# A change to a kernel

A Trainium2 kernel in raw Bass. Each change is traced through the code before it is run; then its result is given, and at the end why.

## The inputs

From the reference program:

~~~python
D_MODEL = 1024
BATCH = 1
SEQ = 1024
DEPTH = 2
DEC_BATCH = 8
DEC_SEQ = 16
PAST_LEN = 256
CHUNK = 64
META = 16
N_HEADS = 16
HEAD_DIM = 64
N_KV_A = 2
WINDOW = 128
WIN_CHUNKS = WINDOW // CHUNK
N_KV_B = 1
N_IDX_HEADS = 8
IDX_DIM = 64
TOPK_MAX = 256
Q_BLOCK = 128
D_FF = 2816
CONV_W = 3
NUM_BUCKETS = 32
MAX_DISTANCE = 128
EPS = 1e-6
N_A = (DEPTH + 1) // 2
N_B = DEPTH // 2
QKV_A = (N_HEADS + 2 * N_KV_A) * HEAD_DIM
QKV_B = (N_HEADS + 2 * N_KV_B) * HEAD_DIM
IN_B = QKV_B + N_IDX_HEADS * IDX_DIM + IDX_DIM + N_IDX_HEADS
SPLIT_B = (N_HEADS * HEAD_DIM, (N_HEADS + N_KV_B) * HEAD_DIM, QKV_B,
           QKV_B + N_IDX_HEADS * IDX_DIM, QKV_B + N_IDX_HEADS * IDX_DIM + IDX_DIM)
kernel_name = "hybrid_swa_sink_dsa_convffn_stream_step"
_drawn_inputs = setup_inputs
def setup_inputs(seed: int = 0) -> dict:
    key = jax.random.key(seed)
    ks = jax.random.split(key, 32)
    f32 = jnp.float32
    nbuf = min(WINDOW, PAST_LEN)
    def nrm(k, shape, scale=1.0):
        return jax.random.normal(k, shape, f32) * scale
    return {
        "x_prompt": nrm(ks[0], (BATCH, SEQ, D_MODEL)),
        "x_sample": nrm(ks[1], (DEC_BATCH, DEC_SEQ, D_MODEL)),
        "cache_meta_k_a": nrm(ks[2], (N_A, DEC_BATCH, META, N_KV_A, HEAD_DIM)),
        "cache_meta_v_a": nrm(ks[3], (N_A, DEC_BATCH, META, N_KV_A, HEAD_DIM)),
        "cache_win_k_a": nrm(ks[4], (N_A, DEC_BATCH, nbuf, N_KV_A, HEAD_DIM)),
        "cache_win_v_a": nrm(ks[5], (N_A, DEC_BATCH, nbuf, N_KV_A, HEAD_DIM)),
        "cache_meta_k_b": nrm(ks[6], (N_B, DEC_BATCH, META, N_KV_B, HEAD_DIM)),
        "cache_meta_v_b": nrm(ks[7], (N_B, DEC_BATCH, META, N_KV_B, HEAD_DIM)),
        "cache_k_b": nrm(ks[8], (N_B, DEC_BATCH, PAST_LEN, N_KV_B, HEAD_DIM)),
        "cache_v_b": nrm(ks[9], (N_B, DEC_BATCH, PAST_LEN, N_KV_B, HEAD_DIM)),
        "cache_kidx_b": nrm(ks[10], (N_B, DEC_BATCH, PAST_LEN, IDX_DIM)),
        "state_conv": nrm(ks[11], (DEPTH, DEC_BATCH, CONV_W - 1, D_FF)),
        "meta_tokens": nrm(ks[12], (META, D_MODEL)),
        "rpe_table": nrm(ks[13], (NUM_BUCKETS, N_HEADS), 0.5),
        "g_attn": 1.0 + nrm(ks[14], (DEPTH, D_MODEL), 0.01),
        "g_ffn": 1.0 + nrm(ks[15], (DEPTH, D_MODEL), 0.01),
        "g_final": 1.0 + nrm(ks[16], (D_MODEL,), 0.01),
        "w_qkv_a": nrm(ks[17], (N_A, D_MODEL, QKV_A), D_MODEL ** -0.5),
        "sinks_a": nrm(ks[18], (N_A, N_HEADS), 0.5),
        "w_o_a": nrm(ks[19], (N_A, N_HEADS * HEAD_DIM, D_MODEL), (N_HEADS * HEAD_DIM) ** -0.5),
        "w_in_b": nrm(ks[20], (N_B, D_MODEL, IN_B), D_MODEL ** -0.5),
        "w_o_b": nrm(ks[21], (N_B, N_HEADS * HEAD_DIM, D_MODEL), (N_HEADS * HEAD_DIM) ** -0.5),
        "w_gate": nrm(ks[22], (DEPTH, D_MODEL, D_FF), D_MODEL ** -0.5),
        "w_up": nrm(ks[23], (DEPTH, D_MODEL, D_FF), D_MODEL ** -0.5),
        "conv_w": nrm(ks[24], (DEPTH, CONV_W, D_FF), CONV_W ** -0.5),
        "conv_b": nrm(ks[25], (DEPTH, D_FF), 0.01),
        "w_down": nrm(ks[26], (DEPTH, D_FF, D_MODEL), D_FF ** -0.5),
    }
def setup_inputs(seed=0):
    import zlib
    import numpy as np
    out = dict(_drawn_inputs(seed))
    spreads = {}
    factors = {'g_attn': 2.943, 'g_ffn': 2.876, 'g_final': 5.714, 'sinks_a': 7.798, 'conv_b': 3.336}
    for name, (base, spread) in spreads.items():
        noise = np.random.default_rng([zlib.crc32(name.encode()), seed]).standard_normal(out[name].shape)
        drawn = base * np.exp(spread * noise) if base else spread * noise
        out[name] = __import__('jax').numpy.asarray(drawn.astype(out[name].dtype))
    for name, factor in factors.items():
        out[name] = (out[name] * factor).astype(out[name].dtype)
    return out
~~~

## The kernel

This version passes the check below. Parts that the changes do not touch are left out, as marked.

~~~python
from contextlib import ExitStack
import numpy as np
import concourse.bass as bass
from concourse import mybir
F32 = mybir.dt.float32
F32R = mybir.dt.float32r
I32 = mybir.dt.int32
I16 = mybir.dt.int16
U16 = mybir.dt.uint16
BF16 = mybir.dt.bfloat16
ALU = mybir.AluOpType
ACT = mybir.ActivationFunctionType
P = 128
D_MODEL = 1024
SEQ = 1024
META = 16
DEC_BATCH = 8
DEC_SEQ = 16
PAST = 256
# ... lines 20 to 22 left out
HD = 64
KV_A = 2
IDX_HEADS = 8
# ... lines 26 to 33 left out
KT = D_MODEL // P
FT = D_FF // P
SAMPLE = DEC_BATCH * DEC_SEQ
MAIN = META + SEQ
T = MAIN + SAMPLE + 2
NCH = 3
# ... lines 40 to 77 left out
def build(nc, a, out):
    with ExitStack() as ctx:
        def sem(name):
            return ctx.enter_context(nc.semaphore(name))
# ... lines 82 to 102 left out
        ident = sb("ident", [P, P])
# ... lines 104 to 128 left out
        hreg = region(
# ... lines 130 to 154 left out
        assert 4 * (8 * 544 + 12 * 128 + 3 * 548 + 9 * 128 + 512) < FULL
        assert 4 * (16 * 256 + 4 * CW + 2 * XBW) <= FULL
        XH, XL = x12["xh"], x12["xl"]
        first = XL[:, :, META + 512:META + 512 + 288].bitcast(F32)
        x3 = region(
            FULL,
            [("q", [P, KT, T], F32)],
            [("crow", [20, 2, D_FF], F32), ("grow", [5, D_MODEL], F32), ("tab", [BUCKETS, HEADS], F32),
# ... lines 163 to 170 stand in the diff
            4 * (3 * T + 1024) + 96,
            [("ga", [P, GA], F32), ("ac", [P, GA], F32), ("gb", [P, T], F32)],
            [("sq0", [P, T], F32), ("sq1", [P, T], F32), ("acc", [P, T], F32)],
            [("skip_t0", [P, T], F32), ("skip_t1", [P, T], F32), ("skip_t2", [P, T], F32), ("brow", [HEADS, FLEN], F32)],
            [("kt0", [P, T], F32), ("kt1", [P, T], F32), ("vf", [P, T], F32),
             ("kts_a", [P, 2, 160], F32), ("sbias_a", [P, 2, 160], F32)],
            [("skip_k", [P, 2 * T], F32), ("pta_v", [P, 2, 512], F32)],
            [("sbias_b", [P, 2, 288], F32), ("ptb_x", [P, 512], F32), ("skip_p1", [P, T - 1088], F32), ("skip_kt", [P, T], F32),
             ("xb2", [P, XBW], F32)],
            [("kit", [P, T], F32), ("kt2", [P, T], F32), ("ki_old", [P, 4, 2, P], F32),
             ("ki_spare", [P, T - 1024], F32), ("rl1", [P, 1024], F32)],
            [("skip_k0", [P, T], F32), ("kit2", [P, T], F32)],
# ... lines 183 to 185 left out
        with ExitStack() as st:
            far = [psum(f"ps_far{i}", [P, 1024], st) for i in range(2)]
            near = psum("ps_near", [P, 512], st)
            po = psum("ps_out", [P, 512], st)
        with ExitStack() as st:
            ps = [psum(f"ps_gemm{i}", [P, NCH, 512], st) for i in range(2)]
        psum("ps_region", [P, 6 * 512])
        tb = [psum(f"ps_tr{i}", [P, 512]) for i in range(2)]
# ... lines 194 to 198 left out
        pe_tr = sem("pe_transposed")
        tr_out = [sem("tr_out_dve"), sem("tr_out_act")]
# ... lines 201 to 204 left out
        evac = [sem("gemm_out0"), sem("gemm_out1")]
# ... lines 206 to 226 left out
        for kind, c0, n in proj_a:
# ... lines 228 to 231 left out
        C_FFA = len(chunks)
        C_PB = C_FFA + 3 * FT
# ... lines 234 to 236 left out
        for i, (kind, c0, n) in enumerate(proj_b):
# ... lines 238 to 242 left out
        J_FFA = J_WOA + KT
        J_PB = J_FFA + 12 * (FT // 2)
# ... lines 245 to 269 left out
        def cols(t):
            return slice(META + P * t, META + P * (t + 1))
        def scols(b):
            return slice(MAIN + DEC_SEQ * b, MAIN + DEC_SEQ * (b + 1))
# ... lines 274 to 284 left out
        G_KI = G_CTX_A + 6
        G_KIS = G_KI + 2
# ... lines 287 to 452 left out
        def score_counts():
            got, count = [[], []], 0
            for layer in range(2):
                for i in range(NU):
                    t = UNITS[i]["t"]
                    two = layer and t is not None and 3 <= t < 6
                    got[layer].append((count + 1, count + (2 if two else 1)))
                    count = got[layer][-1][1]
            return got
# ... lines 462 to 468 stand in the diff
        kth_in = sem("kth_in")
        ix_raw = sem("index_products_done")
# ... lines 471 to 476 stand in the diff
        cand_new = sem("candidate_ready")
        act_cnt = sem("act_counts_done")
        p_scaled = sem("projections_scaled")
# ... lines 480 to 535 left out
        def residual(dve, j, m, i=None):
            wait_at(dve, mm_done, j + 1, 12, i)
            dve.tensor_tensor(c3(h[:, m, :]), c3(h[:, m, :]), pse(j), ALU.add).then_inc(evac[j % 2], 1)
        def ffn_act(act, copy, l, j0):
            def tile(F, u, i, jd):
# ... lines 541 to 546 left out
                copy(x3["gu_hi"][:, u, :], x4["gb"][:]).then_inc(guh_done, 1)
# ... lines 548 to 553 left out
        def ffn_dve(dve, l, j0):
# ... lines 555 to 587 left out
            def gate(F, u, j, i):
# ... lines 589 to 592 left out
            def up(F, u, j, i):
                wait_at(dve, gul_done, F, 2, i)
                wait_at(dve, mm_done, j + 1, 12, i)
                dve.tensor_tensor(c3(gb[:]), pse(j), c3(R[:]), ALU.mult).then_inc(evac[j % 2], 1)
                wait_at(dve, evac[j % 2], j // 2 + 1, 6, i)
# ... lines 598 to 602 left out
                dve.tensor_tensor(gv, gv, acs, ALU.mult).then_inc(prod_done, 1)
# ... lines 604 to 627 left out
        def take_ctx(eng, copy, g0, who):
            for gi in range(6):
# ... lines 630 to 633 left out
                eng.wait_ge(pe_tr, g + 1)
                copy(x3["ctx_rows"][:, 4 * gi * P:4 * gi * P + n], tb[g % 2][0:18, 0:n]).then_inc(tr_out[g % 2], 1)
        IX = [(i, t, p) for i in range(IDX_HEADS // 2) for t in range(2, QT) for p in range(2)]
        NIX = len(IX)
        IXC = []
# ... lines 639 to 645 left out
        NIXC = len(IXC)
        half, half_c = NIX // 2, NIXC // 2
# ... lines 648 to 659 left out
        def low_kept(c):
# ... lines 661 to 664 left out
            if c < 6:
                o = 1024 * (5 - c)
                return x4["ki_old"][:].rearrange("p b a n -> p (b a n)").bitcast(U16)[:, o:o + n]
# ... lines 668 to 673 left out
        def tile_masks(t):
            return SRCH_OPS + 1 + max(n for n, (c, _) in enumerate(MASK_STEPS) if c == t - 2)
        STREAM_MASKS = SRCH_OPS + 7
# ... lines 677 to 683 stand in the diff
            return hreg["scm"][:, sc_off[t]:sc_off[t] + width_b(t)]
        block = ctx.enter_context(nc.Block())
        @block.sync
        def _(sp):
# ... lines 688 to 695 left out
            def load_ffn(l, c0):
                gate, up = a["w_gate"][l], a["w_up"][l]
# ... lines 698 to 715 left out
            def store_ctx(l, g0):
                sp.wait_ge(tr_out[0], (g0 + 7) // 2)
                sp.wait_ge(tr_out[1], (g0 + 6) // 2)
# ... lines 719 to 721 left out
            sp.dma_start(ident[:], a["c_ident"]).then_inc(ident_in, 16)
            sp.dma_start(x3["grow"][0:2], a["g_attn"]).then_inc(gains_in, 16)
            sp.dma_start(x3["grow"][2:4], a["g_ffn"]).then_inc(gains_in, 16)
            sp.dma_start(x3["grow"][4:5], a["g_final"].rearrange("(a d) -> a d", a=1)).then_inc(gains_in, 16)
# ... lines 726 to 731 left out
            for l in range(2):
                sp.dma_start(x3["crow"][0:16, l, :], a["state_conv"][l].rearrange("b w f -> (b w) f")).then_inc(const_in, 16)
                sp.dma_start(x3["crow"][16:19, l, :], a["conv_w"][l]).then_inc(const_in, 16)
                sp.dma_start(x3["crow"][19:20, l, :], a["conv_b"][l:l + 1]).then_inc(const_in, 16)
            sp.dma_start(x3["tab"][:], a["rpe_table"]).then_inc(const_in, 16)
            sp.dma_start(x3["bsel"][:], a["c_bucket"]).then_inc(const_in, 16)
# ... lines 738 to 751 left out
            sp.wait_ge(tr_out[1], 12)
            sp.dma_start(bias_dram.rearrange("h p f -> h p f"), x4["brow"][:].unsqueeze(1).to_broadcast([HEADS, P, FLEN])).then_inc(bias_out, 16)
            j = J_PA
            sp.wait_ge(evac[j % 2], j // 2 + 1)
# ... lines 756 to 779 left out
            sp.wait_ge(tr_out[0], (G_KV_A + 3) // 2 + (G_KV_A + 3) % 2)
            sp.wait_ge(tr_out[1], (G_KV_A + 4) // 2)
# ... lines 782 to 812 left out
            sp.dma_start(wk[:, 0:keep, :], ck[:, DEC_SEQ:, :]).then_inc(stores, 16)
            sp.dma_start(wv[:, 0:keep, :], cv[:, DEC_SEQ:, :]).then_inc(stores, 16)
# ... lines 815 to 824 left out
            for c in range(C_PB, C_PB + 3):
                load_w(c)
            store_ctx(0, G_CTX_A)
            for par in range(2):
                sp.wait_ge(evac[par], (J_PB - par + 1) // 2)
            sp.dma_start(park_dram, h[:].rearrange("p k n -> p (k n)")).then_inc(parked, 16)
            sp.wait_ge(const_in, 16 * N_CONST)
            sp.wait_ge(s_srow, 2)
            sp.dma_start(kth_c[:], a["c_kth"]).then_inc(kth_in, 16)
            sp.wait_ge(ctx_out, 32)
# ... lines 835 to 847 stand in the diff
            sp.wait_ge(evac[J_PB % 2], J_PB // 2 + 1)
            sp.dma_start(x4["kit2"][64:128, :], x4["kit"][0:64, :]).then_inc(ki_dup, 16)
            for par in range(2):
                g = G_KI + par
                sp.wait_ge(tr_out[g % 2], g // 2 + 1)
            kitok = hreg["kitok"]
            sp.dma_start(wi_dram, kitok[:, 8, HD:HD + IDX_HEADS]).then_inc(wi_out, 16)
# ... lines 855 to 857 left out
            for p in range(2):
                for h2 in range(IDX_HEADS // 2):
                    r0 = 64 * p + 16 * h2
                    sp.dma_start(x3["wi_rows"][r0:r0 + 16, :], bass.AP(
                        tensor=wi_dram.tensor, offset=2 * h2 + p, ap=[[IDX_HEADS, 16], [16 * IDX_HEADS, DEC_BATCH]]),
# ... lines 863 to 871 stand in the diff
                    for c0, n, o in ((256, 16, 127 + 128), (128, 128, 127)):
                        sp.dma_start(x4["sbias_b"][16 * h2:16 * h2 + 16, p, c0:c0 + n], bass.AP(
                            tensor=bias_dram.tensor, offset=(2 * h2 + p) * S + o, ap=[[FLEN - 1, 16], [1, n]])).then_inc(sbb_in, 16)
            for c in range(C_PB + 8, C_PB + 12):
                load_w(c)
            sp.wait_ge(pe_tr, G_KV_B + 3)
            sp.dma_start(x4["kt2"][64:128, :], x4["kt2"][0:64, :]).then_inc(kb_dup, 16)
            for g in range(G_KV_B + 1, G_KV_B + 3):
                sp.wait_ge(tr_out[g % 2], g // 2 + 1)
            kvtok = hreg["kvtok"]
            for kv, (ip, im, isam) in enumerate(((6, 9, 14), (7, 10, 15))):
                d = slice(HD * kv, HD * (kv + 1))
# ... lines 884 to 886 left out
            def load_stream(b):
# ... lines 888 to 896 left out
                for h2 in range(8):
                    sp.dma_start(hreg["mask_s"][16 * h2:16 * h2 + 16, :],
                                 hreg["sc_s"][16 * b:16 * b + 16, 0:272]).then_inc(mask_in, 16)
# ... lines 900 to 918 left out
            for c in range(C_WOB + 3, C_FFB):
                if c == C_WOB + 5:
                    sp.wait_ge(p_mul, 2 * NU)
                    for m in range(KT):
                        sp.dma_start(h[:, m, :], park_dram[:, m * T:(m + 1) * T]).then_inc(back[m], 16)
# ... lines 924 to 929 left out
            for tt in range(9):
                for g in (G_FIN + 2 * tt, G_FIN + 2 * tt + 1):
                    sp.wait_ge(tr_out[g % 2], g // 2 + 1)
# ... lines 933 to 937 left out
        def _(pool):
# ... lines 939 to 1007 left out
            def add_stream_masks(i):
# ... lines 1009 to 1011 left out
                if b >= 0:
                    pool.wait_ge(mask_in, 16 * 8 * (b + 1))
                    pool.wait_ge(p_red, RED[1][STREAM_AT[b - 1]]["end"])
                    pool.tensor_tensor(rreg["comb_s"][:, :, 0:272], x4["sbias_b"][:, :, 0:272],
                                       hreg["mask_s"][:].unsqueeze(1).to_broadcast([P, 2, 272]), ALU.add).then_inc(p_comb, 1)
                else:
                    pool.tensor_copy(rreg["comb_s"][:, :, 256:272], x4["sbias_b"][:, :, 256:272]).then_inc(p_comb, 1)
            def add_masks(i):
# ... lines 1020 to 1038 left out
                pool.tensor_tensor(dst, bias, mask.unsqueeze(1).to_broadcast([P, 2, mask.shape[1]]), ALU.add).then_inc(p_comb, 1)
# ... lines 1040 to 1046 left out
            for par in range(2):
                pool.wait_ge(evac[par], (J_WOA - par + 1) // 2)
# ... lines 1049 to 1058 left out
            def scale_rows(i):
                j = J_PB + i
                pool.wait_ge(evac[j % 2], j // 2 + 1)
                dst = x4["kt2"][:] if i == 5 else q[:, i - 6, :]
                pool.tensor_tensor(dst, dst, R[:], ALU.mult).then_inc(p_scaled, 1)
            def set_masks_b():
# ... lines 1065 to 1067 left out
                pool.wait_ge(ix_sum, DEC_BATCH)
                m01 = hreg["m01"]
                pool.memset(m01[:], 0.0).then_inc(masks, 1)
                for c in range(6):
                    pool.memset(hreg["scm"][:, sc_off[c + 2]:sc_off[c + 2] + META], 0.0).then_inc(masks, 1)
                pool.wait_ge(masks, 1)
                pool.memset(m01[0:64, 80:144], BIG).then_inc(masks, 1)
                pool.memset(m01[0:64, 144 + 208:416], BIG).then_inc(masks, 1)
                pool.memset(x4["sbias_b"][:, :, 0:P], 0.0).then_inc(zb, 1)
                pool.memset(hreg["sb_vc"][0:96, :], 0.0).then_inc(sv_zero, 1)
            for i, (kind, c0, n) in enumerate(proj_b):
# ... lines 1079 to 1084 stand in the diff
                    set_masks_b()
            for i in range(len(proj_b) - 2, len(proj_b)):
                split(C_WOB + i - len(proj_b) + 2)
# ... lines 1088 to 1111 left out
            add_squares(4)
        @block.tensor
        def _(pe):
# ... lines 1115 to 1121 stand in the diff
                wh, wl = whi[c % 3], wlo[c % 3]
                for k in range(KT):
                    if gate is not None:
                        pe.wait_ge(xl_done, gate + k + 1)
                    for w, x in ((wh, x_hi), (wh, x_lo), (wl, x_hi)):
# ... lines 1127 to 1132 stand in the diff
                pe.wait_ge(tr_out[0], (g + 1) // 2)
                pe.wait_ge(tr_out[1], g // 2)
                for i in range(NCH):
                    if i == 2:
                        pe.wait_ge(ss_out, 3 * m + 1)
                    pe.matmul(tb[i % 2][:, 0:CH], mean_w[:], x4["acc"][:, i * CH:(i + 1) * CH],
                              start=True, stop=True).then_inc(ss_done, 1)
            def ffn(c0, j0, m, gu0, g_ctx):
                guh, gul = x3["gu_hi"], x3["gu_lo"]
                gemm(c0, j0, XH, XL, gate=8 * m)
# ... lines 1143 to 1145 left out
                def job(c, j, i, n_it):
                    pe.wait_ge(w_split, c + 1 + 6 * i)
                    pe.nop(nofuse=True)
                    pe.wait_ge(evac[j % 2], j // 2 + 6 * i)
# ... lines 1150 to 1157 left out
                def down(c, j, i, f_done):
# ... lines 1159 to 1162 left out
                    for m_ in range(KT):
                        pe.wait_ge(evac[(j + m_) % 2], (j + m_) // 2 + 6 * i)
# ... lines 1165 to 1182 left out
            def ctx_transposes(l, g0):
                pe.wait_ge(conv_step, 3 * FT * (l + 1))
                for gi in range(6):
# ... lines 1186 to 1188 left out
                    mm.then_inc(pe_tr, 1)
# ... lines 1190 to 1193 left out
            def prompt(layer, lead, scores, keys, values, meta_values):
# ... lines 1195 to 1211 left out
                def products(g):
# ... lines 1213 to 1221 left out
                    bank, slot = out_bank(layer, i), pt_slot(layer, g["v"])
# ... lines 1223 to 1307 left out
            pe.wait_ge(evac[j % 2], j // 2 + 1)
            for gi in range(2):
# ... lines 1310 to 1313 left out
                mm.then_inc(pe_tr, 1)
# ... lines 1315 to 1317 left out
            pe.transpose(tb[g % 2][:, P:2 * P], x4["vf"][:, MAIN:MAIN + SAMPLE], ident[:]).then_inc(pe_tr, 1)
# ... lines 1319 to 1323 left out
            mm.then_inc(pe_tr, 1)
# ... lines 1325 to 1336 left out
            def scores_a(i):
# ... lines 1338 to 1346 left out
                lhs = [q[HD * r:HD * (r + 1), pr, cols(t)] for r in range(2)]
# ... lines 1348 to 1367 left out
            for par in range(2):
                pe.wait_ge(evac[par], (J_WOA - par + 1) // 2)
            pe.wait_ge(tr_out[0], (G_END_A + 1) // 2)
            pe.wait_ge(tr_out[1], G_END_A // 2)
# ... lines 1372 to 1378 left out
            for m_ in range(KT):
                gemm(C_WOA + m_, J_WOA + m_, OH, XL)
            ffn(C_FFA, J_FFA, 1, 0, G_CTX_A)
            gemm(C_PB, J_PB, XH, XL, HD + IDX_HEADS, gate=16)
            square_sum(2, G_KI)
            gemm(C_PB + 1, J_PB + 1, XH, XL)
            pe.wait_ge(ss_out, 9)
            pe.wait_ge(evac[J_PB % 2], J_PB // 2 + 1)
            for par in range(2):
                g = G_KI + par
                tr_free(g)
                for i, tt in enumerate((range(0, 5), range(5, 9))[par]):
# ... lines 1391 to 1447 stand in the diff
            gemm(C_PB + 7, J_PB + 7, XH, XL)
            pe.wait_ge(p_scaled, 1)
            for gi in range(3):
                if gi == 2:
                    gemm(C_PB + 8, J_PB + 8, XH, XL)
                g = G_KV_B + gi
                tr_free(g)
                if gi:
                    pe.wait_ge(tr_out[(g - 1) % 2], (g - 1) // 2 + 1)
# ... lines 1457 to 1460 left out
                mm.then_inc(pe_tr, 1)
# ... lines 1462 to 1471 left out
            def stream_scores_b(i, b, o):
                pe.wait_ge(p_q, DEC_BATCH + 1 + b + 2)
# ... lines 1474 to 1476 left out
                for p in range(2):
                    r = slice(HD * p, HD * (p + 1))
                    lhs, x = hreg["qs_b"][r, :], far[p]
# ... lines 1480 to 1486 left out
            def scores_b(i):
# ... lines 1488 to 1494 left out
                lhs = [q[HD * r:HD * (r + 1), pr, cols(t)] for r in range(2)]
# ... lines 1496 to 1531 left out
            for par in range(2):
                pe.wait_ge(evac[par], (J_WOB - par + 1) // 2)
            pe.wait_ge(tr_out[0], (G_END_B + 1) // 2)
            pe.wait_ge(tr_out[1], G_END_B // 2)
# ... lines 1536 to 1562 left out
        def take_rows(eng, copy, g):
            eng.wait_ge(pe_tr, g + 1)
            bank = tb[g % 2]
# ... lines 1566 to 1579 left out
            copy(dst, src).then_inc(tr_out[g % 2], 1)
        def take_pair_probs(eng, copy, layer, g):
            j, bank, w = g["j"], tb[g["j"] % 2], g["w"]
            eng.wait_ge(p_tr, j + 1)
            if g["keys"] is not None:
# ... lines 1585 to 1588 left out
                copy(dst, bank[:, 0:w]).then_inc(p_ev[j % 2], 1)
# ... lines 1590 to 1596 left out
            copy(pt_slot(layer, v)[:, 0:w], bank[:, 0:w]).then_inc(p_ev[j % 2], 1)
        def take_kv_a(eng, copy, g):
            eng.wait_ge(pe_tr, g + 1)
            i = g - G_KV_A
            bank = tb[g % 2]
# ... lines 1602 to 1609 left out
            ins.then_inc(tr_out[g % 2], 1)
        @block.scalar
        def _(act):
            def copy(dst, src, scale=1.0):
                return act.activation(dst, src, ACT.Copy, scale=scale)
            def norm(m, j_prev):
                if m == 1:
                    act.wait_ge(stores, 16 * 22)
                for k in range(KT):
                    if m:
                        j = j_prev - KT + k
                        act.wait_ge(evac[j % 2], j // 2 + 1)
                    if m < 4:
                        copy(XH[:, k, :], h[:, k, :], gT[:, k, NORM_G[m]:NORM_G[m] + 1]).then_inc(xh_done, 1)
# ... lines 1624 to 1627 left out
                for i in range(NCH if m < 4 else 0):
                    act.wait_ge(ss_done, 3 * m + i + 1)
                    act.activation(R[:, i * CH:(i + 1) * CH], tb[i % 2][:, 0:CH], ACT.Sqrt, bias=eps[:, 0:1]).then_inc(ss_out, 1)
            def prompt(layer):
# ... lines 1632 to 1635 left out
                def probs(i, r):
                    act.wait_ge(p_red, RED[layer][i]["near", r])
# ... lines 1638 to 1653 left out
            act.wait_ge(tr_out[0], (G_X + 1) // 2)
            act.wait_ge(tr_out[1], G_X // 2)
            act.wait_ge(dve_setup, 3)
            norm(0, 0)
            for g in range(G_X, G_LOAD):
                take_rows(act, copy, g)
            act.wait_ge(mm_done, J_WOA)
            for g in range(G_KV_A, G_END_A):
                if g % 2:
                    take_kv_a(act, copy, g)
            prompt(0)
            norm(1, J_FFA)
            ffn_act(act, copy, 0, J_FFA)
# ... lines 1667 to 1701 stand in the diff
                    x = view(c)
                    if k == 2:
                        act.wait_ge(act_cnt, 3 * n_before + 1)
                    out_ = x4["rl1"][:].bitcast(BF16)[:, 1024 * (k % 2):1024 * (k % 2) + x.shape[1]]
                    act.activation(out_, x, ACT.Sign, bias=candm[:, c:c + 1], scale=-1.0,
                                   accum_out=cnt[:, c:c + 1]).then_inc(act_cnt, 1)
            def take_projection(i):
                j = J_PB + i
                act.wait_ge(mm_done, j + 1)
                if i == 5:
                    copy(c3(x4["kt2"][:]), pse(j)).then_inc(evac[j % 2], 1)
                else:
                    copy(c3(q[:, i - 6, :]), pse(j), -HD ** -0.5).then_inc(evac[j % 2], 1)
            def take_kv_b(g):
                act.wait_ge(pe_tr, g + 1)
                k = 4 * (g - G_KV_B)
                m = min(4, 10 - k)
                copy(hreg["kvtok"][:, k:k + m, :], tb[1][:, 0:P * m].rearrange("p (k n) -> p k n", k=m)).then_inc(tr_out[g % 2], 1)
            act.wait_ge(ix_sum, DEC_BATCH)
# ... lines 1721 to 1736 left out
            act.activation(rs_f[:], far[0][:, 0:9], ACT.Sqrt, bias=eps[:, 0:1]).then_inc(rs_out, 1)
        @block.vector
        def _(dve):
            def copy(dst, src):
                return dve.tensor_copy(dst, src)
            def low_part(m, k):
                dve.wait_ge(xh_done, 8 * m + k + 1)
                g = gT[:, k, NORM_G[m]:NORM_G[m] + 1]
                dve.scalar_tensor_tensor(XL[:, k, :], h[:, k, :], g, XH[:, k, :].bitcast(F32),
                                         ALU.mult, ALU.subtract).then_inc(xl_done, 1)
# ... lines 1747 to 1773 left out
            def prompt(layer, reduce_far, reduce_near, between):
                def finish(i):
# ... lines 1776 to 1781 left out
                    dve.tensor_tensor(rreg["o_scaled"][:, i % 2, :], out_bank(layer, i)[:, 0:P],
                                      pt_slot(layer, g["v"])[:, P * k:P * (k + 1)], ALU.mult).then_inc(p_mul, 1)
# ... lines 1784 to 1813 left out
            dve.memset(h[:, :, T - 2:T], 0.0).then_inc(dve_setup, 1)
# ... lines 1815 to 1824 left out
            for i, (kind, c0, _) in enumerate(proj_a):
# ... lines 1826 to 1835 left out
                ins.then_inc(evac[j % 2], 1)
            dve.wait_ge(mm_done, J_WOA)
            for par in range(2):
                dve.wait_ge(evac[par], (J_WOA - par + 1) // 2)
# ... lines 1840 to 1846 left out
            dve.memset(OH[:, :, T - 2:T].bitcast(F32), 0.0).then_inc(pad_done, 1)
# ... lines 1848 to 1878 left out
            add_and_norm(2, J_PB - KT)
            dve.wait_ge(sq_done, 24)
            dve.wait_ge(mm_done, J_PB + 1)
            dve.tensor_tensor(c3(x4["kit"][0:72, :]), pse(J_PB)[0:72], c3(R[0:72, :]), ALU.mult).then_inc(evac[J_PB % 2], 1)
            dve.wait_ge(parked, 16)
            dve.wait_ge(ctx_out, 32)
            def take_qi(i):
                j = J_PB + 1 + i
# ... lines 1887 to 1893 stand in the diff
                dve.tensor_tensor(c3(dst[:]), pse(j), c3(R[:]), ALU.mult).then_inc(evac[j % 2], 1)
            take_qi(0)
            kitok = hreg["kitok"]
            for par in range(2):
                g = G_KI + par
                dve.wait_ge(pe_tr, g + 1)
                n = (5, 4)[par]
                src = tb[g % 2][:, 0:72 * n].rearrange("p (k c) -> p k c", k=n)
                dve.tensor_copy(kitok[:, 5 * par:5 * par + n, 0:HD], src[:, :, 0:HD])
                dve.tensor_scalar(kitok[:, 5 * par:5 * par + n, HD:], src[:, :, HD:], wi_scale, None, ALU.mult).then_inc(tr_out[g % 2], 1)
            take_qi(1)
            def add_scores(n):
                i, t, p = IX[n]
                hd = 2 * i + p
                dst = search_cols(t - 2)
                dve.wait_ge(ix_relu, relu_done(n))
                w = kitok[:, t, HD + hd:HD + hd + 1]
                src = rl(n)[:, 0:P * (t + 1)]
                if hd == 0:
                    dve.tensor_scalar(dst, src, w, None, ALU.mult).then_inc(ix_acc, 1)
                else:
                    dve.wait_ge(ix_acc, n if p else n - 2 * (QT - 2) + 2)
# ... lines 1916 to 1933 stand in the diff
                return small[:, o:o + n]
            sign, pred, tmp, need, bv = F(0), F(35), F(43), F(50), F(57, 6)
            kk, above, bits_made = tb[0][:, 0:7], tb[0][:, 8:15], F(21)
# ... lines 1937 to 1939 left out
                ins.then_inc(srch, 1)
                step[0] += 1
                dve.wait_ge(srch, step[0])
            inadm = [search_cols(c)[0:64, P * (c + 2) + 64:P * (c + 3)] for c in range(6)]
# ... lines 1944 to 1950 stand in the diff
                    x = view(c)
                    if n_before or k >= 2:
                        wait_at(dve, cnt_done, 4 * n_before + k - 1, 4 * per, i)
# ... lines 1954 to 1980 left out
            def bits(view, kind, top, rounds, unroll):
# ... lines 1982 to 1986 left out
                with dve.Fori(0, rounds) as i:
                    for j in range(unroll):
# ... lines 1989 to 1993 left out
                        dve.scalar_tensor_tensor(candm, pred, bv[:, j:j + 1], above, ALU.mult, ALU.add).then_inc(cand_new, 1)
                    wait_at(dve, cand_new, CAND[kind] + unroll, unroll, i)
                    dve.scalar_tensor_tensor(bv, bv, 2.0 ** -unroll, bv, ALU.mult, ALU.bypass).then_inc(srch, 1)
# ... lines 1997 to 2020 left out
            def mask_step(c, k, made):
# ... lines 2022 to 2026 left out
                if k == 0:
                    dve.tensor_scalar(x, x, sign[:, c:c + 1], None, ALU.mult).then_inc(srch, 1)
# ... lines 2029 to 2044 left out
            def reduce_far_b(i, r):
                t = UNITS[i]["t"]
                F = far_keys(t)
# ... lines 2048 to 2126 left out
~~~

## The check

Each version is built for the chip and then run in the instruction-level simulator with its race detector on. The run must end, and the outputs must be finite and agree with the reference within bounds. A version can fail by a data race, a semaphore race, a deadlock, NaN or inf, wrong values, a read of memory that it has not written, or a refusal by the build. The simulator fills memory that was never written with NaN and refuses most reads of bytes that still belong to an earlier tile.

## Change 1, to the kernel above

~~~diff
--- before.py
+++ after.py
@@ -163,8 +163,10 @@
              ("bsel", [BUCKETS, FLEN], F32)],
             [("oh", [P, KT, T], F32R)],
             [("gu_hi", [P, 2, T], F32R), ("gu_lo", [P, 2, T], F32R), ("ctx_rows", [18, D_FF], F32)],
-            [("skip_q", [P, 6, T], F32), ("qis", [P, DEC_BATCH, IDX_HEADS // 2, DEC_SEQ], F32),
-             ("to_stream", [P, DEC_BATCH, P], F32), ("kit_s", [P, 2, PAST], F32), ("wi_rows", [P, DEC_BATCH], F32)],
+            [("rl2", [P, 1024], F32), ("rl3", [P, 1024], F32), ("kit_s", [P, DEC_BATCH, PAST], F32),
+             ("ki_new", [P, 4, 2, P], F32), ("rl_s", [P, 4, 272], F32), ("skip_q", [P, 6 * T - 6208], F32),
+             ("qis", [P, DEC_BATCH, IDX_HEADS // 2, DEC_SEQ], F32),
+             ("to_stream", [P, DEC_BATCH, P], F32), ("wi_rows", [P, DEC_BATCH], F32)],
         )
         q, OH = x3["q"], x3["oh"]
         x4 = region(
@@ -462,7 +464,7 @@
         SC = score_counts()
         parked = sem("residual_parked")
         ki_dup = sem("index_keys_both_halves")
-        ki_in = [sem(f"index_keys_in{i}") for i in range(4)]
+        ki_in = [sem(f"index_keys_in{i}") for i in range(DEC_BATCH)]
         tos_in = sem("to_stream_in")
         wi_out = sem("index_weights_out")
         wi_in = sem("index_weights_in")
@@ -471,6 +473,9 @@
         ix_relu = sem("index_relu_done")
         ix_acc = sem("index_scores_added")
         ix_sum = sem("index_stream_summed")
+        ix_sraw = sem("index_stream_products_done")
+        ix_srelu = sem("index_stream_relu_done")
+        tos_scaled = sem("to_stream_scaled")
         sc_done = sem("stream_scores_out")
         srch = sem("search_step")
         cnt_done = sem("counts_done")
@@ -677,7 +682,21 @@
         cnt = small[:, 7:14]
         candm = small[:, 28:35]
         def rl(n):
-            return hreg["rl0"] if n % 2 == 0 else x4["rl1"]
+            return (hreg["rl0"], x4["rl1"], x3["rl2"], x3["rl3"])[n % 4]
+        def ki_cached(b):
+            return (x4["ki_old"] if b < 4 else x3["ki_new"])[:, b % 4, :, :]
+        J_MIX = J_PB + 3
+        MIX = half_c // 2
+        assert J_MIX % 2 == 1
+        def ix_bank(m, p):
+            if m >= half_c:
+                return far[p][:, 512 * (m % 2):512 * (m % 2) + 512]
+            return tb[p][:] if m % 2 == 0 else ps[m >= MIX][:, p, :]
+        def stream_bank(b):
+            return po if b % 2 == 0 else tb[0]
+        def stream_behind(m):
+            b = (m - half_c - 4) // 2
+            return b if m >= half_c + 4 and m % 2 == half_c % 2 and b < DEC_BATCH else None
         def mask_b(t):
             if t < 2:
                 return hreg["m01"][:, 144 * t:144 * t + width_b(t)]
@@ -835,13 +854,11 @@
             sp.wait_ge(mm_done, J_PB)
             sp.dma_start(x3["to_stream"][:], a["c_to_stream"]).then_inc(tos_in, 16)
             def load_ki(b):
-                if b >= 4:
-                    sp.wait_ge(pe_tr, G_KIS + b - 4 + 1)
                 src = a["cache_kidx_b"][0, b].rearrange("(a p) d -> p a d", p=P)
                 for p in range(2):
-                    sp.dma_start(x4["ki_old"][:, b % 4, :, HD * p:HD * (p + 1)], src).then_inc(ki_in[b % 4], 16)
+                    sp.dma_start(ki_cached(b)[:, :, HD * p:HD * (p + 1)], src).then_inc(ki_in[b], 16)
             sp.wait_ge(ss_done, 9)
-            for b in range(4):
+            for b in range(DEC_BATCH):
                 load_ki(b)
             for c in range(C_PB + 3, C_PB + 5):
                 load_w(c)
@@ -863,9 +880,8 @@
                         allow_slow_non_contiguous=True).then_inc(wi_in, 16)
             for c in range(C_PB + 5, C_PB + 8):
                 load_w(c)
-            for b in range(4, DEC_BATCH):
-                load_ki(b)
-            sp.wait_ge(ix_raw, NIXC + DEC_BATCH)
+            sp.wait_ge(ix_raw, NIXC)
+            sp.wait_ge(ix_sraw, DEC_BATCH)
             S = P * FLEN
             for p in range(2):
                 for h2 in range(8):
@@ -1079,6 +1095,11 @@
                 if i == 1:
                     add_squares(2)
                 split(C_PB + i, n)
+                if i == 4:
+                    pool.wait_ge(tos_in, 16)
+                    pool.wait_ge(wi_in, 16 * IDX_HEADS)
+                    pool.tensor_tensor(x3["to_stream"][:], x3["to_stream"][:],
+                                       x3["wi_rows"][:].unsqueeze(2).to_broadcast([P, DEC_BATCH, P]), ALU.mult).then_inc(tos_scaled, 1)
                 if i - 2 >= 5:
                     scale_rows(i - 2)
                 if i == 8:
@@ -1115,7 +1136,7 @@
             def tr_free(g):
                 if g >= 2:
                     pe.wait_ge(tr_out[g % 2], g // 2)
-            def gemm(c, j, x_hi, x_lo, n=P, gate=None):
+            def gemm(c, j, x_hi, x_lo, n=P, gate=None, between=None):
                 pe.wait_ge(w_split, c + 1)
                 if j >= 2:
                     pe.wait_ge(evac[j % 2], j // 2)
@@ -1127,6 +1148,8 @@
                         for m in range(NCH):
                             mm = pe.matmul(ps[j % 2][0:n, m, 0:CH], w[:, k, 0:n], x[:, k, m * CH:(m + 1) * CH],
                                            start=(k == 0 and w is wh and x is x_hi), stop=(k == KT - 1 and w is wl))
+                        if between is not None and x is x_lo:
+                            between(k)
                 mm.then_inc(mm_done, 1)
             def square_sum(m, g):
                 pe.wait_ge(acc_done, 7 * (m + 1))
@@ -1391,57 +1414,67 @@
                     c = cols(tt) if tt < 8 else slice(MAIN, MAIN + SAMPLE)
                     mm = pe.transpose(tb[g % 2][:, 72 * i:72 * (i + 1)], x4["kit"][0:72, c], ident[0:72, 0:72])
                 mm.then_inc(pe_tr, 1)
-            gemm(C_PB + 2, J_PB + 2, XH, XL)
-            def index_products(m0, m1):
-                pe.wait_ge(ki_dup, 16)
-                for par in range(2):
-                    j = J_PB + (3 if m0 == 0 else 5) - 1 - par
-                    pe.wait_ge(evac[j % 2], j // 2 + 1)
-                for m in range(m0, m1):
-                    x = IXC[m]
-                    if m >= 2:
-                        pe.wait_ge(ix_relu, 2 * (m - 1))
-                    o = 512 * (m % 2)
-                    for p in range(2):
-                        r = slice(HD * p, HD * (p + 1))
-                        mm = pe.matmul(far[p][:, o:o + x["c1"] - x["c0"]], hreg[f"qi{x['i'] % 2}"][r, cols(x["t"])],
-                                       (x4["kit2"] if p else x4["kit"])[r, META + x["c0"]:META + x["c1"]], start=True, stop=True)
-                    mm.then_inc(ix_raw, 1)
-                pe.wait_ge(ix_relu, 2 * m1)
-            index_products(0, half_c)
-            gemm(C_PB + 3, J_PB + 3, XH, XL)
-            gemm(C_PB + 4, J_PB + 4, XH, XL)
-            index_products(half_c, NIXC)
             def cached(b):
                 g = G_KIS + b
-                pe.wait_ge(ki_in[b % 4], 32 * (b // 4 + 1))
+                pe.wait_ge(ki_in[b], 32)
                 tr_free(g)
                 for i in range(2):
-                    mm = pe.transpose(tb[g % 2][:, P * i:P * (i + 1)], x4["ki_old"][:, b % 4, i, :], ident[:])
+                    mm = pe.transpose(tb[g % 2][:, P * i:P * (i + 1)], ki_cached(b)[:, i, :], ident[:])
                 mm.then_inc(pe_tr, 1)
-            def add_stream(b):
-                pe.wait_ge(ix_acc, NIX + b + 1)
-                pe.matmul(near[:, 0:272], x3["to_stream"][:, b, :], rl(NIX + b)[:, 0:272],
-                          start=(b == 0), stop=(b == DEC_BATCH - 1)).then_inc(ix_sum, 1)
-            pe.wait_ge(tos_in, 16)
-            cached(0)
-            for b in range(DEC_BATCH):
-                n = NIX + b
-                if b + 1 < DEC_BATCH:
-                    cached(b + 1)
-                g = G_KIS + b
-                pe.wait_ge(tr_out[g % 2], g // 2 + 1)
-                pe.wait_ge(ix_relu, 2 * NIXC + b - 1)
+            gemm(C_PB + 2, J_PB + 2, XH, XL, between=cached)
+            def index_chunk(m):
+                x = IXC[m]
+                if m >= 2:
+                    pe.wait_ge(ix_relu, 2 * (m - 1))
+                for p in range(2):
+                    r = slice(HD * p, HD * (p + 1))
+                    mm = pe.matmul(ix_bank(m, p)[:, 0:x["c1"] - x["c0"]], hreg[f"qi{x['i'] % 2}"][r, cols(x["t"])],
+                                   (x4["kit2"] if p else x4["kit"])[r, META + x["c0"]:META + x["c1"]], start=True, stop=True)
+                mm.then_inc(ix_raw, 1)
+            def mixed(j):
+                m0 = MIX * (j - J_MIX)
+                def some(k):
+                    if k == 0:
+                        pe.wait_ge(evac[(j - 1) % 2], (j - 1) // 2 + 1)
+                        if j == J_MIX:
+                            pe.wait_ge(ki_dup, 16)
+                            for g in (G_KIS + DEC_BATCH - 2, G_KIS + DEC_BATCH - 1):
+                                pe.wait_ge(tr_out[g % 2], g // 2 + 1)
+                    for m in range(m0 + k * MIX // KT, m0 + (k + 1) * MIX // KT):
+                        index_chunk(m)
+                gemm(C_PB + j - J_PB, j, XH, XL, between=some)
+            mixed(J_MIX)
+            pe.wait_ge(ix_relu, 2 * MIX)
+            mixed(J_MIX + 1)
+            pe.wait_ge(ix_relu, 2 * half_c)
+            for par in range(2):
+                j = J_MIX + 1 - par
+                pe.wait_ge(evac[j % 2], j // 2 + 1)
+            def stream_products(b):
+                if b >= 2:
+                    pe.wait_ge(ix_srelu, b - 1)
+                bank = stream_bank(b)
                 for p in range(2):
                     r = slice(64 * p, 64 * p + 64)
                     lhs = x3["qis"][r, b, :, :].rearrange("p h t -> p (h t)")
-                    pe.matmul(far[n % 2][r, 0:PAST], lhs, x3["kit_s"][r, b % 2, :], start=True, stop=True)
-                    mm = pe.matmul(far[n % 2][r, PAST:PAST + DEC_SEQ], lhs, (x4["kit2"] if p else x4["kit"])[r, scols(b)],
+                    pe.matmul(bank[r, 0:PAST], lhs, x3["kit_s"][r, b, :], start=True, stop=True)
+                    mm = pe.matmul(bank[r, PAST:PAST + DEC_SEQ], lhs, (x4["kit2"] if p else x4["kit"])[r, scols(b)],
                                    start=True, stop=True)
-                mm.then_inc(ix_raw, 1)
-                if b:
-                    add_stream(b - 1)
+                mm.then_inc(ix_sraw, 1)
+            def add_stream(b):
+                pe.wait_ge(ix_srelu, b + 1)
+                pe.matmul(near[:, 0:272], x3["to_stream"][:, b, :], x3["rl_s"][:, b % 4, :],
+                          start=(b == 0), stop=(b == DEC_BATCH - 1)).then_inc(ix_sum, 1)
+            pe.wait_ge(tos_scaled, 1)
+            for m in range(half_c, NIXC):
+                index_chunk(m)
+                b = stream_behind(m)
+                if b is not None:
+                    stream_products(b)
+                    if b:
+                        add_stream(b - 1)
             add_stream(DEC_BATCH - 1)
+            pe.wait_ge(ix_relu, 2 * NIXC)
             pe.wait_ge(sc_done, 1)
             gemm(C_PB + 5, J_PB + 5, XH, XL)
             gemm(C_PB + 6, J_PB + 6, XH, XL)
@@ -1667,35 +1700,29 @@
             take_ctx(act, copy, G_CTX_A, 1)
             norm(2, J_PB)
             act.wait_ge(parked, 16)
+            def take_cached(b):
+                g = G_KIS + b
+                act.wait_ge(pe_tr, g + 1)
+                copy(x3["kit_s"][:, b, :], tb[g % 2][:, 0:PAST]).then_inc(tr_out[g % 2], 1)
             def relu_chunk(m, p):
                 x = IXC[m]
                 act.wait_ge(ix_raw, m + 1)
-                if x["c0"] == 0 and x["unit"]:
-                    act.wait_ge(ix_acc, 2 * x["unit"] - 1 + p)
-                o = 512 * (m % 2)
-                act.activation(rl(p)[:, x["c0"]:x["c1"]], far[p][:, o:o + x["c1"] - x["c0"]], ACT.Relu).then_inc(ix_relu, 1)
+                if x["c0"] == 0 and x["unit"] >= 2:
+                    act.wait_ge(ix_acc, 2 * x["unit"] - 3 + p)
+                act.activation(rl(2 * x["unit"] + p)[:, x["c0"]:x["c1"]], ix_bank(m, p)[:, 0:x["c1"] - x["c0"]],
+                               ACT.Relu).then_inc(ix_relu, 1)
+            def relu_stream(b):
+                act.wait_ge(ix_sraw, b + 1)
+                if b >= 4:
+                    act.wait_ge(ix_sum, b - 3)
+                act.activation(x3["rl_s"][:, b % 4, :], stream_bank(b)[:, 0:272], ACT.Relu).then_inc(ix_srelu, 1)
+            for b in range(DEC_BATCH):
+                take_cached(b)
             for m in range(NIXC):
                 for p in range(2):
                     relu_chunk(m, p)
-            def relu_stream(b):
-                n = NIX + b
-                act.wait_ge(ix_raw, NIXC + b + 1)
-                if b >= 2:
-                    act.wait_ge(ix_sum, b - 1)
-                else:
-                    act.wait_ge(ix_acc, n - 1)
-                act.activation(rl(n)[:, 0:272], far[n % 2][:, 0:272], ACT.Relu).then_inc(ix_relu, 1)
-            def take_cached(b):
-                g = G_KIS + b
-                act.wait_ge(pe_tr, g + 1)
-                if b >= 2:
-                    act.wait_ge(ix_raw, NIXC + b - 1)
-                copy(x3["kit_s"][:, b % 2, :], tb[g % 2][:, 0:PAST]).then_inc(tr_out[g % 2], 1)
-            take_cached(0)
-            for b in range(DEC_BATCH):
-                if b + 1 < DEC_BATCH:
-                    take_cached(b + 1)
-                relu_stream(b)
+                if stream_behind(m) is not None:
+                    relu_stream(stream_behind(m))
             def counts(view, cand_at, n_before):
                 act.wait_ge(cand_new, cand_at)
                 for k, c in enumerate(ACT_COLS):
@@ -1887,7 +1914,7 @@
                 dve.wait_ge(mm_done, j + 1)
                 dst, src = hreg[f"qi{i % 2}"], ps[j % 2]
                 if i >= 2:
-                    dve.wait_ge(ix_raw, half_c)
+                    dve.wait_ge(ix_raw, MIX * (i - 1))
                 o = MAIN - 2 * CH
                 dve.tensor_tensor(x3["qis"][:, :, i, :], src[:, 2, o:o + SAMPLE].rearrange("p (b t) -> p b t", b=DEC_BATCH),
                                   R[:, MAIN:MAIN + SAMPLE].rearrange("p (b t) -> p b t", b=DEC_BATCH), ALU.mult)
@@ -1916,18 +1943,12 @@
                     dve.scalar_tensor_tensor(dst, src, w, dst, ALU.mult, ALU.add).then_inc(ix_acc, 1)
             for g in (G_KI, G_KI + 1):
                 dve.wait_ge(tr_out[g % 2], g // 2 + 1)
-            for n in range(half):
-                add_scores(n)
-            take_qi(2)
-            take_qi(3)
+            for i in range(2):
+                for n in range(half // 2 * i, half // 2 * (i + 1)):
+                    add_scores(n)
+                take_qi(2 + i)
             for n in range(half, NIX):
                 add_scores(n)
-            dve.wait_ge(wi_in, 16 * IDX_HEADS)
-            for b in range(DEC_BATCH):
-                n = NIX + b
-                dve.wait_ge(ix_relu, 2 * NIXC + b + 1)
-                x = rl(n)[:, 0:272]
-                dve.tensor_scalar(x, x, x3["wi_rows"][:, b:b + 1], None, ALU.mult).then_inc(ix_acc, 1)
             dve.wait_ge(ix_sum, DEC_BATCH)
             dve.tensor_copy(hreg["sc_s"][:, 0:272], near[:, 0:272]).then_inc(sc_done, 1)
             def F(o, n=7):
@@ -1944,7 +1965,7 @@
             bufs = (x4["rl1"], x4["ki_old"][:].rearrange("p a b n -> p (a b n)"))
             unread = (hreg["ptb_h"][:].bitcast(BF16), cs[:].rearrange("p f n -> p (f n)").bitcast(BF16))
             dve.wait_ge(sc_done, 1)
-            dve.wait_ge(ix_acc, NIX + DEC_BATCH)
+            dve.wait_ge(ix_acc, NIX)
             dve.wait_ge(kth_in, 16)
             def counts(view, n_before, i=None, per=0):
                 for k, c in enumerate(DVE_COLS):
~~~

### Trace

1. Hunks in order.
- The x3 row gains `rl2`, `rl3`, eight-slot `kit_s`, `ki_new`, `rl_s` and a smaller `skip_q`.
- `ki_in` grows from 4 to 8. New semaphores: `ix_sraw`, `ix_srelu`, `tos_scaled`.
- `rl(n)` cycles over four buffers. New helpers: `ki_cached`, `ix_bank`, `stream_bank`, `stream_behind`.
- SP loads all eight cached keys early, then waits for `ix_raw` and `ix_sraw`.
- Pool scales `to_stream` by `wi_rows` at i == 4.
- `gemm` takes `between`. PE interleaves `cached` and index chunks with the gemms, and stream products with chunks.
- ACT is reordered. DVE's `take_qi` waits and loops change, and its stream scaling is removed.

2. Space. T = 16+1024+128+2 = 1170. The new names take 1024+1024+2048+1024+1088 = 6208 floats. `skip_q` is 7020-6208 = 812, so `qis` still starts at about 7020. The end is about 7020+512+1024+8 = 8564, under q's 9360. It fits.

3. Could the early bytes still be in use? `ki_new` covers floats 4096..5120, over `gu_lo` and `ctx_rows`. SP loads it after `sp.wait_ge(ctx_out, 32)` and `sp.wait_ge(mm_done, J_PB)`, so both the context store and the ffn matmuls are over. `kit_s`, `rl2` and `rl3` are written by ACT after `pe_tr` of `cached`, later on PE than the ffn. `rl_s` also overlaps `ctx_rows`; its order runs ctx_out, ki_in, PE, ACT. Closed.

4. `between(k)` fires only where `x is x_lo`, once per k, giving `cached(0)` to `cached(7)`. The gemm's last `mm` comes from the third product, so `mm_done` sits on the true end. `cached(0)` needs G_KI evacuated by DVE, whose `take_qi(0)` needs only gemm C_PB+1. From `cached(2)` on they need ACT's `take_cached`, first in ACT's new order. The two DMAs on each `ki_in[b]` total 32, the value waited for. No cycle.

5. Chunk counts. Eight query tiles leave t = 2..7, so NIX = 48. With 512-wide chunks each head pair has 1+1+2+2+2+2 = 10, so NIXC = 40, half_c = 20, MIX = 10. The builder of `IXC` is left out; `far` slots of 512 fit this reading. `k*MIX//KT` runs 0,1,2,3,5,6,7,8,10, covering every chunk.

6. PSUM during `mixed(J_MIX)`. The gemm writes ps[1]; even chunks use tb[0]/tb[1], odd ones ps[0] banks 0 and 1. Is ps[0] free? At k == 0, `pe.wait_ge(evac[(j - 1) % 2], ...)` covers J_PB+2. The tb banks wait for tr_out of G_KIS+6 and +7. Reuse at m waits `ix_relu` 2(m-1), which is both relus of m-2. For J_MIX+1 the gemm takes ps[0] after `ix_relu` 20, and odd chunks take ps[1] after evac of J_PB+3. The parity depends on unseen projection counts, but the assert states it; no printed line contradicts it.

7. Deadlock inside the second mixed gemm? PE at k = 0 needs `take_qi(2)`. DVE first does add_scores 0..11, needing relus of chunks 0..9, already issued in the first gemm, then `ix_raw` 10. `take_qi(3)` needs add_scores 12..23, mm_done of J_PB+4 and `ix_raw` 20, all issued before PE waits for its evac. PE's `ki_dup` wait depends on SP passing load_w of C_PB+3 and +4, whose splits precede Pool's new wait.

8. qi buffers. `qi0` is read by chunks 0..9, then rewritten after `ix_raw` 10. `qi1` is read by 10..19, rewritten after 20. Chunks 20..39 run after both evacs. Each `take_qi` increments on its second write, after `qis`; the Trainium skill's PSUM page calls the VectorE queue strict FIFO, so `qis` has landed too.

9. Four rl buffers. n = 2*unit+p reuses the slot of n-4, whose add makes `ix_acc` n-3 = 2*unit-3+p, exactly the wait. Unit 2, p 0 waits 1; unit 23, p 1 waits 44. The relu order m, p is unchanged, so counts behind `relu_done` keep their meaning.

10. Stream. `stream_behind` gives m = 24→0, 26→1, ..., 38→7. Banks alternate po and tb[0]; product b waits `ix_srelu` b-1, which frees b-2. po is ps[1]'s third bank, near its second; both are free after the evac and `ix_relu` 40 waits. `relu_stream(4)` waits `ix_sum` 1, PE's add 0, issued at m = 26. PE's `add_stream(b-1)` needs relu b-1, which ACT runs right after chunk 2(b-1)+24. No cycle. Each bank receives 64+64 rows and 272 columns, so `rl_s` is fully written.

11. The two row halves share a stream bank. The skill's PSUM page measures collisions between row tiles in one bank × quadrant; these land in partitions 0..63 and 64..127, different quadrants. They do not accumulate, so the second `start=True` loses nothing. `near` accumulates alone in its bank.

12. Pool multiply. Both inputs are SBUF, `[P, 8, 128]` with `[P, 8, 1]` broadcast. `tos_in` 16 and `wi_in` 128 (8 DMAs) are awaited. wi_in needs only G_KI evacuation. PE waits `tos_scaled`. Is the sum unchanged? Partition k's weight for b multiplies row k either way, in fp32.

13. Removed waits: `ix_sum` 8 used to imply all `add_scores`; now it does not. Who relied on it? Pool's `set_masks_b` writes `m01` and `scm`. At i == 8 `scale_rows(6)` comes first and waits evac of J_PB+6, after PE's `sc_done` wait. DVE raises `sc_done` behind every add_scores in its FIFO. ACT's `take_projection` writes of kt2 and q (over `rl2`/`rl3`) wait mm_done beyond `sc_done` as well. ACT's Sign writes wait `cand_new`, later still on DVE. DVE itself waits `ix_acc` NIX before searching. Closed.

14. SP's `sbias_b` load overwrites `kit`. Its last readers are the chunks and stream products, covered by `ix_raw` 40 and `ix_sraw` 8. The `ki_old` slots are no longer reloaded, so dropping the pe_tr wait costs nothing. PE awaits `ix_relu` 80 before gemm C_PB+5 reuses far[1].

15. No fault is found. The riskiest new access is DVE's late read of `rl2`/`rl3` against the projection writes to q, closed by `pe.wait_ge(sc_done, 1)`. Residual doubt lies in omitted lines: J_PB parity, hidden waits on old counts, and the semaphore total. The forecast is a pass.

Verdict before the run: it passes the check (chance of passing: 80 in 100).

### Result

The version passed the check. It also gave the right result on a Trainium2 chip.

## Why change 1 passed

A near version failed with a semaphore race:

~~~text
SemaphoreRace: PE (I-6914) waits for semaphore $136 index_keys_in0 >= 32, which can be met by SP (I-368) (incremented it to 16), SP (I-369) (incremented it to 32) and also by SP (I-376) (incremented it to 48), SP (I-377) (incremented it to 64): on hardware the wait may pass after either.
~~~

From that version to this one:

~~~diff
--- before.py
+++ after.py
@@ -465,5 +465,5 @@
         parked = sem("residual_parked")
         ki_dup = sem("index_keys_both_halves")
-        ki_in = [sem(f"index_keys_in{i}") for i in range(4)]
+        ki_in = [sem(f"index_keys_in{i}") for i in range(DEC_BATCH)]
         tos_in = sem("to_stream_in")
         wi_out = sem("index_weights_out")
@@ -857,5 +857,5 @@
                 src = a["cache_kidx_b"][0, b].rearrange("(a p) d -> p a d", p=P)
                 for p in range(2):
-                    sp.dma_start(ki_cached(b)[:, :, HD * p:HD * (p + 1)], src).then_inc(ki_in[b % 4], 16)
+                    sp.dma_start(ki_cached(b)[:, :, HD * p:HD * (p + 1)], src).then_inc(ki_in[b], 16)
             sp.wait_ge(ss_done, 9)
             for b in range(DEC_BATCH):
@@ -1417,5 +1417,5 @@
             def cached(b):
                 g = G_KIS + b
-                pe.wait_ge(ki_in[b % 4], 32 * (b // 4 + 1))
+                pe.wait_ge(ki_in[b], 32)
                 tr_free(g)
                 for i in range(2):
~~~

The easiest place to break was the cached key load. The passing kernel held back loads 4 to 7 with `sp.wait_ge(pe_tr, G_KIS + b - 4 + 1)`, so each semaphore had only one load's two DMAs outstanding. Change 1 gives all eight loads their own bytes, drops that wait and issues them together. What keeps it right is one semaphore per load: `ki_in = [sem(f"index_keys_in{i}") for i in range(DEC_BATCH)]`, `.then_inc(ki_in[b], 16)` and `pe.wait_ge(ki_in[b], 32)`. Two DMAs of 16 make exactly 32, and nothing else raises that semaphore.

The near version kept `ki_in[b % 4]`. For `index_keys_in0` the message lists I-368 and I-369 (16, 32), likely b = 0, and I-376 and I-377 (48, 64), likely b = 4, with nothing between the pairs that waits for PE. The message shows the race: the wait for 32 can also be met by later increments that are ordered neither after that wait nor after the increments it counted. The Trainium skill's "DMA: Bandwidth & Descriptors" agrees: DMAs in flight on one semaphore can fill the count with early engine completions before the first has landed. In the near version PE could then transpose keys not yet there; not run on a chip.

The trace in hindsight. The forecast was right. Step 4 decided it: two DMAs "total 32, the value waited for", on a semaphore private to b. It did not name the removed `pe_tr` wait as the reason that privacy matters; step 14 dismissed that wait by bytes alone, and step 15 chose another line as riskiest.
Step 12 is false in "wi_in needs only G_KI evacuation": SP also passes `sp.wait_ge(evac[J_PB % 2], J_PB // 2 + 1)` and two `load_w` calls first. No cycle follows.
Step 8's "so `qis` has landed too" is an inference from queue order. Steps 5 and 6 rested on the left-out `IXC` builder and projection counts. The build settles the parity assert, and the run settles the doubts about old counts.

To carry over. When a change prefetches more DMA loads and removes the consumer wait that spaced them, check that every load in flight has its own completion semaphore, or that no wait counts only some of the loads in flight on a shared one, even if each already has its own buffer.
